# A change to a kernel

A Trainium2 kernel in Tile. Each change is traced through the code before it is run; then its result is given, and at the end why.

## The inputs

From the reference program:

~~~python
D_MODEL = 1024
BATCH = 1
SEQ = 2048
DEPTH = 1
PLE_DIM = 256
EPS = 1e-6
GM_WIDTH = 512
GM_GROUPS = 8
GM_CHUNK = 128
HG_HEADS = 4
HG_KEY = 128
HG_VAL = 128
HG_CHUNK = 64
HG_KW = HG_HEADS * HG_KEY
HG_VW = HG_HEADS * HG_VAL
IN_SPLITS = [GM_WIDTH, GM_WIDTH, HG_KW, HG_KW, HG_VW, HG_VW, D_MODEL, D_MODEL]
IN_COLS = sum(IN_SPLITS)
N_GROUPS = 4
EXP_PER_GROUP = 8
N_EXPERTS = N_GROUPS * EXP_PER_GROUP
TOP_K = 2
D_EXPERT = 512
MOE_BLOCK = 128
kernel_name = "hybrid_gmlp_hgrn2_hmoe_block"
_drawn_inputs = setup_inputs
def setup_inputs(seed: int = 0) -> dict:
    key = jax.random.key(seed)
    ks = jax.random.split(key, 24)
    def nrm(k, shape, scale):
        return jax.random.normal(k, shape, jnp.float32) * scale
    def gain(k, shape):
        return 1.0 + 0.05 * jax.random.normal(k, shape, jnp.float32)
    L = DEPTH
    return {
        "x": nrm(ks[0], (BATCH, SEQ, D_MODEL), 1.0),
        "p": nrm(ks[1], (DEPTH, BATCH, SEQ, PLE_DIM), 1.0),
        "g_mix": gain(ks[2], (L, D_MODEL)),
        "w_in": nrm(ks[3], (L, D_MODEL, IN_COLS), D_MODEL ** -0.5),
        "gm_ln_g": gain(ks[4], (L, GM_WIDTH)),
        "gm_ln_b": nrm(ks[5], (L, GM_WIDTH), 0.02),
        "gm_w_sp": nrm(ks[6], (L, GM_GROUPS, GM_CHUNK, GM_CHUNK), 0.1 * GM_CHUNK ** -0.5),
        "gm_b_sp": gain(ks[7], (L, GM_GROUPS, GM_CHUNK)),
        "w_up_a": nrm(ks[8], (L, GM_WIDTH, D_MODEL), GM_WIDTH ** -0.5),
        "hg_lb_param": gain(ks[9], (L + 1, HG_KW)),
        "hg_norm_g": gain(ks[10], (L, HG_VW)),
        "w_up_b": nrm(ks[11], (L, HG_VW, D_MODEL), HG_VW ** -0.5),
        "w_out": nrm(ks[12], (L, D_MODEL, D_MODEL), D_MODEL ** -0.5),
        "g_ffn": gain(ks[13], (L, D_MODEL)),
        "w_grp": nrm(ks[14], (L, D_MODEL, N_GROUPS), D_MODEL ** -0.5),
        "w_exp": nrm(ks[15], (L, D_MODEL, N_EXPERTS), D_MODEL ** -0.5),
        "w1": nrm(ks[16], (L, N_EXPERTS, D_MODEL, D_EXPERT), D_MODEL ** -0.5),
        "w3": nrm(ks[17], (L, N_EXPERTS, D_MODEL, D_EXPERT), D_MODEL ** -0.5),
        "w2": nrm(ks[18], (L, N_EXPERTS, D_EXPERT, D_MODEL), D_EXPERT ** -0.5),
        "g_ple": gain(ks[19], (L, D_MODEL)),
        "w_pg": nrm(ks[20], (L, D_MODEL, D_MODEL), D_MODEL ** -0.5),
        "w_ple": nrm(ks[21], (L, PLE_DIM, D_MODEL), PLE_DIM ** -0.5),
        "g_final": gain(ks[22], (D_MODEL,)),
    }
def setup_inputs(seed=0):
    import zlib
    import numpy as np
    out = dict(_drawn_inputs(seed))
    spreads = {}
    factors = {'gm_ln_g': 26.176, 'gm_ln_b': 42.9, 'hg_lb_param': 21.832, 'g_ple': 6.708}
    for name, (base, spread) in spreads.items():
        noise = np.random.default_rng([zlib.crc32(name.encode()), seed]).standard_normal(out[name].shape)
        drawn = base * np.exp(spread * noise) if base else spread * noise
        out[name] = __import__('jax').numpy.asarray(drawn.astype(out[name].dtype))
    for name, factor in factors.items():
        out[name] = (out[name] * factor).astype(out[name].dtype)
    return out
~~~

## The kernel

This version passes the check below. Parts that the changes do not touch are left out, as marked.

~~~python
from contextlib import ExitStack
import concourse.bass as bass
import concourse.tile as tile
from concourse import mybir
from concourse._compat import with_exitstack
from concourse.masks import make_identity
F32 = mybir.dt.float32
F32R = mybir.dt.float32r
BF16 = mybir.dt.bfloat16
I32 = mybir.dt.int32
U32 = mybir.dt.uint32
U8 = mybir.dt.uint8
AF = mybir.ActivationFunctionType
OP = mybir.AluOpType
AX = mybir.AxisListType
BUSY = [mybir.EngineType.PE, mybir.EngineType.Activation, mybir.EngineType.DVE]
QUEUED = [mybir.EngineType.Pool, mybir.EngineType.SP]
SYNC = mybir.DependencyInfo(mybir.DependencyClass.Sync, mybir.DependencyReason.DATA)
NOSYNC = mybir.DependencyInfo(mybir.DependencyClass.NoSync, mybir.DependencyReason.DATA)
PSUM = bass.MemoryType.PSUM
DRAM = bass.MemoryType.DRAM
T = 2048
D = 1024
KT = D // 128
NT = T // 128
TB = 512
NB = T // TB
MB = TB // 128
GW = 512
HW = 512
NH = 4
PLE = 256
NG = 4
EPG = 8
NE = 32
DE = 512
EPS = 1e-6
BIG = 1e30
GB = 7
RB = 3
UB = 30
SPL = 5
W2B = 8
HGRN = "forget0 R query0 R decay0 og0 R og20 forget1 R att0 query1 state0 decay1 og1 read0 R og21 forget2 R R R norm0 att1 query2 decay2 og2 state1 forget3 read1 R norm1 att2 og22 og3 query3 R state2 decay3 R G og23 att3 G read2 G state3 norm2 G read3 norm3"
PART = "n S P0 P1 h2 l2 h3 l3 T G P2 B0 X h4 l4 B1 h5 l5 x B2 h6 l6 y B3 h7 l7 P3 P4 Y v0 u0 m P5 v1 u1 P6 H0 L0 P7 H1 L1"
ORDER = [EPG * g + i for i in range(EPG) for g in (0, 1, 3, 2)]
EARLY = 4
E0 = 0, 0, 2, 2
LASTP = 2
POOLK = 7,
CUTS = 0, 512, 768, 1024
XB = 6
PB = 5
SB = 3
STEPS = "load+30 product+00 add+20 r add+21 r turn+20 product+01 sigmoid-11 squares+20 squares+21 mult-11 r plus-11 r squares-10 squares-11 sigmoid+00 hi+20 hi+21 r r r lo+20 r lo+21 r r mult+00 r plus+00 r store-20"
LAST1 = "product+00 product+01 product+02 sigmoid-11 r r r r r r r r r r r r store-20 mult-11 plus-11 squares-10 squares-11 scale-10 store-10 sigmoid+00 mult+00 plus+00 sigmoid+01 mult+01 plus+01"
LAST2 = "squares-10 gain-10 some-11 part-10 sigmoid-12 mult-12 plus-12 some-12 root-10 ends-10"
PGE = 3
FIRST = "load+00 W3 load+10 load+20 w0 w1 P0 w2 P1 w3 P2 w4 P3 w5 P4 P5 sig P6 add+00 add+01 turn+00 hi+00 lo+00 hi+01 lo+01 P7 w6 w7 product+00 add+10 add+11 turn+10 squares+00 squares+01 squares+10 squares+11 add+20 add+21 both hi+10 lo+10 hi+11 lo+11 product+01 turn+20 sigmoid+00 hi+20 lo+20 hi+21 lo+21 mult+00 plus+00 squares+20 squares+21 load+30 gfin"
POOLG = 3
FILL = "HHHHEFFFFFFFFF"
def bcast_rows(ap, n, parts=128):
    return bass.AP(tensor=ap.tensor, offset=ap.offset, ap=[[0, parts], [1, n]])
def token_rows(vec, tv, pgrp):
    vec.tensor_single_scalar(tv, tv, 1, op=OP.arith_shift_right)
    vec.tensor_scalar(tv, tv, 4.0, pgrp, op0=OP.mult, op1=OP.add)
@with_exitstack
def tile_hybrid_block(ctx: ExitStack, tc: tile.TileContext, a, out):
# ... lines 69 to 74 left out
    const = ctx.enter_context(tc.tile_pool(name="const", bufs=1))
    dram = ctx.enter_context(tc.tile_pool(name="dram", bufs=1, space=DRAM))
    h2_d = dram.tile([T * 4, D // 4], F32, name="h2_d")
    tab_d = dram.tile([(T + 128) * NE, 1], I32, name="tab_d")
    y_d = dram.tile([2 * T, D], F32, name="y_d")
    ple_d = [dram.tile([128, D], F32, name=f"ple_d{m}") for m in range(NT)]
    x1_d = [dram.tile([128, D], F32, name=f"x1_d{m}") for m in range(NT)]
    ps_a = ctx.enter_context(tc.tile_pool(name="ps_a", bufs=4, space=PSUM))
    ps_b = ctx.enter_context(tc.tile_pool(name="ps_b", bufs=4, space=PSUM))
    def mm():
        return ps_a.tile([128, 512], F32, name="pa")
    def px():
        return ps_b.tile([128, 512], F32, name="pb")
    ident = const.tile([128, 128], F32, name="ident")
    make_identity(nc, ident)
    eps = const.tile([128, 1], F32, name="eps")
    vec.memset(eps, EPS)
    gate = const.tile([128, NT, 2], F32, name="gate")
    counts = const.tile([1, NE], I32, name="counts")
    codes = const.tile([1, NG], I32, name="codes")
    gple = const.tile([128, KT], F32, name="gple")
    pgrp = const.tile([128, 1], F32, name="pgrp")
    plowf = const.tile([128, 1], F32, name="plowf")
    junk = const.tile([128, 512], BF16, name="junk")
    def after(ins, first):
        tc.add_manual_dep(ins.ins, first.ins.name, NOSYNC, reason="order on one engine")
    def in_order(done):
        prev = {}
        for ins in nc.cur_bb.bb.instructions[done:]:
            if ins.engine in prev:
                tc.add_manual_dep(ins, prev[ins.engine].name, NOSYNC, reason="order on one engine")
            prev[ins.engine] = ins
    def rsqrt(y, v, tmp, on_pool=False):
        vec.tensor_scalar(y.bitcast(I32), v.bitcast(I32), -0.5, 1597463007.0, op0=OP.mult, op1=OP.add)
        for _ in range(3):
            if on_pool:
                pool.tensor_tensor(tmp, y, y, op=OP.mult)
                pool.tensor_tensor(tmp, tmp, v, op=OP.mult)
                pool.tensor_scalar(tmp, tmp, -0.5, 1.5, op0=OP.mult, op1=OP.add)
                pool.tensor_tensor(y, y, tmp, op=OP.mult)
                continue
            vec.tensor_tensor(tmp, y, y, op=OP.mult)
            vec.scalar_tensor_tensor(tmp, tmp, -0.5, v, op0=OP.mult, op1=OP.mult)
            vec.scalar_tensor_tensor(y, tmp, 1.5, y, op0=OP.add, op1=OP.mult)
    def rms_scale(ss, n, pl, on_pool=False):
        rs = pl.tile([128, n], F32, name="rs")
        tmp = pl.tile([128, n], F32, name="tmp")
        tot = pl.tile([128, n], F32, name="tot")
        vec.tensor_tensor(tot, ss[:, :, 0], ss[:, :, 1], op=OP.add)
        vec.tensor_scalar(tot, tot, 1.0 / D, EPS, op0=OP.mult, op1=OP.add)
        rsqrt(rs, tot, tmp, on_pool)
        return rs
    with ExitStack() as fin, ExitStack() as route_ctx, ExitStack() as moe_ctx:
        mix_ctx = ExitStack()
        t2 = fin.enter_context(tc.tile_pool(name="t2", bufs=1))
        wple = t2.tile([128, 2, D], F32, name="wple")
        pT = t2.tile([128, 2, TB], F32, name="pT")
        pq = route_ctx.enter_context(tc.tile_pool(name="pq", bufs=1))
        mr = route_ctx.enter_context(tc.tile_pool(name="mr", bufs=1))
        rt = route_ctx.enter_context(tc.tile_pool(name="rt", bufs=1))
        sm = route_ctx.enter_context(tc.tile_pool(name="sm", bufs=2))
        wx = route_ctx.enter_context(tc.tile_pool(name="wx", bufs=8))
        r13 = [fin.enter_context(tc.tile_pool(name="r13a", bufs=4, side="right", reuse_waits="tile"))]
        gran = mix_ctx.enter_context(tc.tile_pool(name="gran", bufs=GB, side="right"))
        wraw = mix_ctx.enter_context(tc.tile_pool(name="wraw", bufs=RB, side="right"))
        mc = mix_ctx.enter_context(tc.tile_pool(name="mc", bufs=1, side="right"))
        wk = mix_ctx.enter_context(tc.tile_pool(name="wk", bufs=UB, side="right"))
        C = {}
        def u(name, dt=F32):
            return wk.tile([128, TB], dt, name=name, tag="u")
        def mcols(name, src, n):
            t = mc.tile([128, n], F32, name=name)
            nc.sync.dma_start(t, src.rearrange("(n p) -> p n", p=128))
            return t
        def wgran(src, n2, n3):
            raw = wraw.tile([128, n2, n3], F32, name="wraw", tag="wraw")
            C["gran"] = nc.sync.dma_start(raw, src)
            hi = gran.tile([128, n2, n3], F32R, name="whi", tag="whi")
            lo = gran.tile([128, n2, n3], F32R, name="wlo", tag="wlo")
# ... lines 154 to 160 left out
            return hi, lo
        def split(src):
            hi = u("hi", F32R)
            act.activation(hi, src, AF.Copy)
            lo = u("lo", F32R)
            vec.tensor_tensor(lo, src, hi.bitcast(F32), op=OP.subtract)
            return hi, lo
        def fm(w, c0, xs):
# ... lines 169 to 179 left out
            return ps
        def tm(w, c0, xs, between=None):
            n_k = w.shape[0] // 128
            wv = w.rearrange("(h k p) c -> h p k c", p=128, k=2)
# ... lines 184 to 199 left out
        mc.tile([128, 1024], F32, name="gap")
        def setup_hgrn():
            C["hng"] = mcols("hng", a["hg_norm_g"][0], NH)
            lbp = [mcols(f"lbp{i}", a["hg_lb_param"][i], NH) for i in range(2)]
            lbm = mc.tile([128, NH], F32, name="lbm")
# ... lines 205 to 210 left out
            C["lb"] = lb = mc.tile([128, NH], F32, name="lb")
            vec.tensor_tensor(lb, lbp[0], lbm, op=OP.mult)
            C["oml"] = oml = mc.tile([128, NH], F32, name="oml")
            vec.tensor_scalar(oml, lb, -1.0, 1.0, op0=OP.mult, op1=OP.add)
            C["moml"] = moml = mc.tile([128, NH], F32, name="moml")
            vec.tensor_scalar(moml, oml, -1.0, None, op0=OP.mult)
            ones = mc.tile([128, 128], F32, name="ones")
            vec.memset(ones, 1.0 / 128.0)
            C["ones"] = mc.tile([128, 128], F32R, name="onesr")
            vec.tensor_copy(C["ones"], ones)
            C["cmask"] = cmask = mc.tile([128, TB], F32, name="cmask")
# ... lines 222 to 228 left out
            C["amask"] = amask = mc.tile([128, 4, 128], U8, name="amask")
            vec.tensor_copy(amask, af)
            C["attm"] = [mc.tile([128, 4, 128], F32, name=f"attm{i}") for i in range(2)]
            C["qz"] = [mc.tile([128, TB], F32, name=f"qz{i}") for i in range(2)]
            for i in range(2):
                vec.memset(C["attm"][i], 0.0)
            C["S0"] = [[mc.tile([128, 128], F32, name=f"S0_{h}_{i}") for i in range(2)] for h in range(NH)]
            for h in range(NH):
                vec.memset(C["S0"][h][0], 0.0)
        def setup_gmlp():
            C["lng"] = mcols("lng", a["gm_ln_g"][0], 4)
            C["wspT"] = wspT = mc.tile([128, 8, 128], F32, name="wspT")
# ... lines 241 to 249 left out
            C["gmB"] = gmB = mc.tile([128, 4, 128], F32, name="gmB")
# ... lines 251 to 265 left out
        def setup_route():
            C["gffn"] = gffn = mr.tile([128, D], F32, name="gffn")
            after(nc.sync.dma_start(gffn, bcast_rows(a["g_ffn"][0], D)), C["gran"])
            C["wr"] = wr = mr.tile([128, KT, 100], F32R, name="wr")
# ... lines 270 to 273 left out
            C["gcol"] = gcol = mr.tile([128, KT], F32, name="gcol")
# ... lines 275 to 277 left out
            C["iota32"] = iota32 = mr.tile([128, NE], F32, name="iota32")
            pool.iota(iota32, pattern=[[1, NE]], base=0, channel_multiplier=0, allow_small_or_imprecise_dtypes=True)
            C["wt4"] = wt4 = mr.tile([128, MB, NG], F32, name="wt4")
            pool.iota(wt4, pattern=[[0, MB], [-1, NG]], base=NG, channel_multiplier=0,
                      allow_small_or_imprecise_dtypes=True)
            C["tokval"] = tokval = mr.tile([128, NT, 2], I32, name="tokval")
            pool.iota(tokval, pattern=[[256, NT], [1, 2]], base=0, channel_multiplier=2)
            C["before"] = before = mr.tile([128, 128], BF16, name="before")
# ... lines 286 to 288 left out
            C["onesb"] = onesb = mr.tile([128, 128], BF16, name="onesb")
            vec.memset(onesb, 1.0)
            C["acc"] = acc = mr.tile([128, NE], BF16, name="acc")
            vec.memset(acc, 0.0)
            C["bits"] = bits = mr.tile([1, 3, NE], F32, name="bits")
# ... lines 294 to 296 left out
            pidx = sm.tile([128, 1], I32, name="pidx")
            plow = sm.tile([128, 1], I32, name="plow")
# ... lines 299 to 308 left out
        def load_x(b):
            xs = []
            ss = sm.tile([128, MB, 2], F32, name="ss")
            for m in range(MB):
                r0 = b * TB + m * 128
                hs = []
                for c in range(2):
                    xt = wx.tile([128, TB], F32, name="xt", tag="xt")
# ... lines 317 to 327 left out
        def build_h(xs):
            h = []
            for k in range(KT):
# ... lines 331 to 334 left out
                if k % 2 == 0:
                    t = r13[0].tile([128, 4, TB], F32R, name="h", tag="w13")
# ... lines 337 to 343 left out
            def __init__(self, b, h, it, h_t):
                self.b, self.h, self.it, self.h_t = b, h, it, h_t
                self.hs = slice(h * 128, (h + 1) * 128)
            def col(self, n):
                return C[n][:, self.h:self.h + 1]
            def forget(self):
                ps = fm(w_in, 1536 + 128 * self.h, self.h_t)
                self.sf = u("sf")
                act.activation(self.sf, ps, AF.Sigmoid)
            def query(self):
                ps = fm(w_in, 1024 + 128 * self.h, self.h_t)
                self.qs = u("qs")
                act.activation(self.qs, ps, AF.Sigmoid)
                vec.tensor_tensor(self.qs, ps, self.qs, op=OP.mult)
            def og(self):
                self.pg = fm(w_in, 2560 + 128 * self.h, self.h_t)
            def og2(self):
                self.so = u("so")
                act.activation(self.so, self.pg, AF.Sigmoid)
# ... lines 363 to 407 left out
            def read(self):
                self.po = px()
                for m in range(MB):
                    o = self.po[:, m * 128:(m + 1) * 128]
                    pe.matmul(o, self.it[m][:, self.hs], self.am[:, m], start=m == 0, stop=False, skip_group_check=True)
                    for c in range(2):
                        pe.matmul(o[:, 64 * c:64 * c + 64], self.Ss[2 * m + c],
                                  self.z[:, 128 * m + 64 * c:128 * m + 64 * c + 64],
                                  start=False, stop=m == MB - 1 and c == 1, skip_group_check=True)
                self.oq = u("oq")
                act.activation(self.oq, self.po, AF.Square)
                self.sq = split(self.oq)
            def norm(self):
                pm = px()
                for i, part in enumerate(self.sq):
                    pe.matmul(pm, C["ones"], part, start=i == 0, stop=i == 1)
                rr = self.oq
                act.activation(rr, pm, AF.Ln, bias=eps)
                act.activation(rr, rr, AF.Exp, scale=-0.5)
                vec.tensor_tensor(rr, self.po, rr, op=OP.mult)
                vec.scalar_tensor_tensor(rr, rr, self.col("hng"), self.so, op0=OP.mult, op1=OP.mult)
                self.out = split(rr)
        def gmlp(h_t, ya):
# ... lines 431 to 444 left out
            mv = sm.tile([128, MB, 2], F32, name="mv")
            for m in range(MB):
                st = sm.tile([128, 6], F32, name="st")
                vec.bn_stats(st, vt[m])
                vec.bn_aggr(mv[:, m], st)
            vr = sm.tile([128, MB], F32, name="vr")
            vy = sm.tile([128, MB], F32, name="vy")
            vtmp = sm.tile([128, MB], F32, name="vtmp")
# ... lines 453 to 471 left out
        def gated(w_up, gate0, j, h_t, y):
            ps = fm(w_in, gate0 + 128 * j, h_t)
            s = u("sgate")
            act.activation(s, ps, AF.Sigmoid)
            ps = fm(w_up, 128 * j, y)
            vec.tensor_tensor(s, ps, s, op=OP.mult)
            return s
        scat = []
        def ple_rows(m4, raw):
            nc.sync.dma_start(raw, p_in[m4 * TB:m4 * TB + TB].rearrange("(m p) c -> p m c", p=128))
        def ple_turn(raw, to):
            for k in range(2):
                pp = px()
                for m in range(MB):
                    pe.transpose(pp[:, m * 128:(m + 1) * 128], raw[:, m, k * 128:(k + 1) * 128], ident)
                vec.tensor_copy(to[:, k], pp)
        def ple_tile(m, turned, o, cols=range(2)):
            for c in cols:
                cs = slice(512 * c, 512 * c + 512)
                ps = mm()
                for k in range(2):
                    pe.matmul(ps, turned[:, k, m * 128:(m + 1) * 128], wple[:, k, cs], start=k == 0, stop=k == 1)
                act.activation(o[:, cs], ps, AF.Copy)
        def load_x1(b):
            x1 = []
            for m in range(MB):
                r0 = b * TB + m * 128
                hs = []
                for c in range(2):
                    xr = wx.tile([128, TB], F32, name="x1l", tag="xt") if b + 1 == NB else u("x1")
                    nc.sync.dma_start(xr, x[r0:r0 + 128, 512 * c:512 * c + 512])
                    hs.append(xr)
                x1.append(hs)
            return x1
        def out_proj(b, mg, x1, ss, between):
            for cg in range(4):
                c = cg // 2
                ps = tm(a["w_out"][0], 256 * cg, mg, lambda: between(cg))
                for m in range(MB):
                    d = x1[m][c][:, (cg % 2) * 256:(cg % 2) * 256 + 256]
                    vec.tensor_tensor(d, d, ps[m // 2][:, (m % 2) * 256:(m % 2) * 256 + 256], op=OP.add)
                if cg % 2:
                    for m in range(MB):
                        mt = b * MB + m
                        (pool if b + 1 < NB or c == 0 else nc.sync).dma_start(x1_d[mt][:, 512 * c:512 * c + 512], x1[m][c])
                        act.activation(junk, x1[m][c], AF.Square, accum_out=ss[:, m, c:c + 1])
        def column(k, x1, new):
            pt = px()
            for m in range(MB):
                pe.transpose(pt[:, m * 128:(m + 1) * 128], x1[m][k // 4][:, (k % 4) * 128:(k % 4) * 128 + 128], ident)
            g = C["gcol"][:, k:k + 1]
            hi = new("hi", F32R)
            act.activation(hi, pt, AF.Copy, scale=g)
            lo = new("lo", F32R)
            vec.scalar_tensor_tensor(lo, pt, g, hi.bitcast(F32), op0=OP.mult, op1=OP.subtract)
            return hi, lo
        def logits(pl, k, part):
            hi, lo = part
            if k == 0:
                pe.matmul(pl[:100], C["wr"][:, k], hi, start=True, stop=False)
            pe.matmul(pl[:36], C["wr"][:, k, 0:36], lo, start=False, stop=False)
            if k:
                pe.matmul(pl[:100], C["wr"][:, k], hi, start=False, stop=k == KT - 1)
# ... lines 535 to 567 left out
        def route(b, pt, rs):
            L = rt.tile([128, MB, 36], F32, name="L")
# ... lines 570 to 572 left out
            gm = rt.tile([128, MB], F32, name="gm")
            vec.tensor_reduce(gm, gl, axis=AX.X, op=OP.max)
            gmb = gm[:, :, None].to_broadcast([128, MB, NG])
            gq = rt.tile([128, MB, NG], F32, name="gq")
            vec.tensor_tensor(gq, gl, gmb, op=OP.is_equal)
            vec.tensor_tensor(gq, gq, C["wt4"], op=OP.mult)
            gw = rt.tile([128, MB], F32, name="gw")
# ... lines 580 to 582 left out
            ep = rt.tile([128, MB, NE], F32, name="ep")
# ... lines 584 to 586 left out
            m8 = rt.tile([128, MB, 8], F32, name="m8")
            i8 = rt.tile([128, MB, 8], U32, name="i8")
# ... lines 589 to 591 left out
            ef = rt.tile([128, MB, 2], F32, name="ef")
            vec.tensor_copy(ef, i8[:, :, 0:2])
            oh = rt.tile([128, MB, 2, NE], F32, name="oh")
# ... lines 595 to 597 left out
            ab = rt.tile([128, MB, NE], BF16, name="ab")
# ... lines 599 to 606 left out
            rk = rt.tile([128, MB, 2], F32, name="rk")
# ... lines 608 to 611 left out
            ad = rt.tile([128, MB, 2], I32, name="ad")
# ... lines 613 to 623 left out
            ge = rt.tile([128, MB, NG], F32, name="ge")
# ... lines 625 to 627 left out
            pg = rt.tile([128, MB], F32, name="pg")
            vec.tensor_reduce(pg, ge, axis=AX.X, op=OP.add)
            vec.reciprocal(pg, pg)
            ed = rt.tile([128, MB], F32, name="ed")
# ... lines 632 to 634 left out
            er = rt.tile([128, MB], F32, name="er")
# ... lines 636 to 642 left out
        def u_pair():
            return [u("hx") for _ in range(2)]
        first = []
        def behind_rows(ld):
            for ins in first:
                tc.add_manual_dep(ld.ins, ins.ins.name, SYNC, reason="the rows come first")
        def load_expert(i):
            e = ORDER[i]
            w13, w2 = [], []
            for t in range(4):
                raw = r13[i % 2].tile([128, 2, 2, 512], F32, name="w13r", tag="w13")
# ... lines 654 to 660 left out
            for k in range(4):
                w2.append(rw.tile([128, D], F32, name="w2r", tag="w2", bufs=W2B))
# ... lines 663 to 671 left out
        for b in range(NB):
# ... lines 673 to 702 left out
            else:
                pturn = {1: pT, 2: pq.tile([128, 2, TB], F32, name="pT2"), 3: pT}
                praw = pq.tile([128, MB, PLE], F32, name="praw")
# ... lines 706 to 719 left out
            ss = sm.tile([128, MB, 2], F32, name="ss1")
            parts = []
            def columns(cg):
                if b + 1 == NB:
                    for _ in range(E0[cg]):
                        next(loading)
                    parts.extend(column(k, x1, u) for k in {2: range(4), 3: range(4, 6)}.get(cg, ()))
# ... lines 727 to 732 left out
        for _ in range(EARLY):
# ... lines 734 to 737 left out
        code = sm.tile([1, 3, NG], F32, name="code")
# ... lines 739 to 745 left out
        xe = moe_ctx.enter_context(tc.tile_pool(name="xe", bufs=1, side="right", reuse_waits="tile"))
        rw = moe_ctx.enter_context(tc.tile_pool(name="rw", bufs=1, side="right", reuse_waits="tile"))
        rh_ctx = ExitStack()
        rh = rh_ctx.enter_context(tc.tile_pool(name="rh", bufs=4, side="right", reuse_waits="tile"))
        pgraw = []
        def load_pg(k2, behind=None):
            t = r13[0].tile([128, 2, D], F32, name="pgraw", tag="w13")
            ld = nc.sync.dma_start(t, a["w_pg"][0, 256 * k2:256 * k2 + 256].rearrange("(k p) c -> p k c", p=128))
            if behind:
                after(ld, behind)
            pgraw.extend((t[:, 0], t[:, 1]))
        puts = []
        def load_table():
            for P in range(4):
                nc.sync.dma_start(tokidx[32 * P:32 * P + 32].rearrange("i (q e) -> i q e", e=NE),
                                  tab_d[0:192 * NE].rearrange("(q i e) o -> i q (e o)", i=32, e=NE))
            vec.tensor_copy(traw, tokidx)
            token_rows(vec, tokidx, pgrp)
        def gather(g, idx, e=0, step=1):
            for q in range(g.shape[1]):
                at = e + q * step
                ins = pool.indirect_dma_start(out=g[:, q], out_offset=None, in_=h2_d,
                                              in_offset=bass.IndirectOffsetOnAxis(ap=idx[:, at:at + 1], axis=0),
                                              bounds_check=4 * T - 1, oob_is_err=False)
            return ins
        def put(y, idx):
            n = D // y.shape[1]
            st = pool.indirect_dma_start(out=y_d.rearrange("r (q c) -> (r q) c", q=n),
                                         out_offset=bass.IndirectOffsetOnAxis(ap=idx, axis=0),
                                         in_=y, in_offset=None, bounds_check=2 * T * n - 1, oob_is_err=False)
            for o in puts:
                tc.declare_no_dep(st.ins, o.ins, reason="rows of other assignments")
            puts.append(st)
        def turn_rows(to, g):
            vec.transpose(to.rearrange("p k (q i) -> p k q i", i=32), g.rearrange("p q (k j) -> p k q j", j=32))
        class Expert:
            def __init__(self, i):
                self.e = ORDER[i]
                self.parts = {}
                self.py = []
            def fetch(self):
                if self.e not in ORDER[0:2]:
                    self.rows = xe.tile([128, 6, 256], F32, name="rows", tag="rows", bufs=2)
                return gather(self.rows, tokidx, self.e, NE)
            def empty(self):
                self.rows = xe.tile([128, 6, 256], F32, name="rows", tag="rows", bufs=2)
                pool.memset(self.rows, 0.0)
            def X(self):
                self.xr = xe.tile([128, KT, 192], F32, name="xr", tag="xr", bufs=2)
                turn_rows(self.xr, self.rows)
            def x(self):
                self.xhi = xl.tile([128, KT, 128], F32R, name="xhi", tag="xhi", bufs=2)
                act.activation(self.xhi, self.xr[:, :, 0:128], AF.Copy)
            def y(self):
                self.xlo = xl.tile([128, KT, 128], F32R, name="xlo", tag="xlo", bufs=2)
                vec.tensor_tensor(self.xlo, self.xr[:, :, 0:128], self.xhi.bitcast(F32), op=OP.subtract)
            def raw(self, k):
                return self.w13[k] if k < KT else self.w2[k - KT].rearrange("p (n c) -> p n c", n=2)
            def hi(self, k):
                t = xe.tile([128, 2, 512], F32R, name="ehi", tag="ehi", bufs=SPL)
                act.activation(t, self.raw(k), AF.Copy)
                self.parts[k] = t, None
            def lo(self, k):
                hi = self.parts[k][0]
                t = xe.tile([128, 2, 512], F32R, name="elo", tag="elo", bufs=SPL)
                vec.tensor_tensor(t, self.raw(k), hi.bitcast(F32), op=OP.subtract)
                self.parts[k] = hi, t
            def P(self, k):
                if k == 0:
                    self.ph = [mm() for _ in range(2)]
                hi, lo = self.parts.pop(k)
                for w, xp in ((hi, self.xhi), (lo, self.xhi), (hi, self.xlo)):
                    for n in range(2):
                        pe.matmul(self.ph[n], xp[:, k], w[:, n], start=k == 0 and w is hi and xp is self.xhi,
                                  stop=k == KT - 1 and xp is self.xlo)
            def S(self):
                self.g = xl.tile([128, 512], F32, name="g", tag="g", bufs=1)
                act.activation(self.g, self.ph[0], AF.Silu)
                vec.tensor_tensor(self.g, self.ph[1], self.g, op=OP.mult)
            def T(self):
                self.pt = px()
                for j in range(4):
                    pe.transpose(self.pt[:, 128 * j:128 * j + 128], self.g[:, 128 * j:128 * j + 128], ident)
            def G(self):
                self.ghi = xl.tile([128, 256], F32R, name="ghi", tag="ghi", bufs=1)
                act.activation(self.ghi, self.pt[:, 0:256], AF.Copy)
                self.glo = xl.tile([128, 256], F32R, name="glo", tag="glo", bufs=1)
                vec.tensor_tensor(self.glo, self.pt[:, 0:256], self.ghi.bitcast(F32), op=OP.subtract)
                self.gt = xl.tile([128, 256], F32, name="gt", tag="gt", bufs=1)
                act.activation(self.gt, self.pt[:, 256:512], AF.Copy)
            def B(self, k):
                if k == 0:
                    self.py = [px() for _ in range(2)]
                js = slice(128 * (k % 2), 128 * (k % 2) + 128)
                if k < 2:
                    hi, lo = self.parts.pop(KT + k)
                    pairs = [(self.ghi, hi), (self.ghi, lo), (self.glo, hi)]
                else:
                    pairs = [(self.gt, self.raw(KT + k))]
                for i, (g, w) in enumerate(pairs):
                    for c in range(2):
                        pe.matmul(self.py[c], g[:, js], w[:, c], start=k == 0 and i == 0, stop=k == 3)
            def Y(self):
                y = xe.tile([128, D], F32, name="y", tag="y", bufs=2)
                for c in range(2):
                    act.activation(y[:, 512 * c:512 * c + 512], self.py[c], AF.Copy)
                put(y, yi[:, self.e:self.e + 1])
            def some(self, s):
                pa, pt, pz = px(), px(), px()
                for k in range(KT):
                    for q in range(4):
                        pe.matmul(pa[32 * q:32 * q + 32, 0:256], self.xr[:, k, 128 + 32 * s:160 + 32 * s],
                                  self.w13[k][:, :, 128 * q:128 * q + 128], start=k == 0, stop=k == KT - 1,
                                  skip_group_check=True)
                t = xl.tile([128, 128], F32, name="sg", tag="sg", bufs=2)
                act.activation(t, pa[:, 0:128], AF.Silu)
                vec.tensor_tensor(t, pa[:, 128:256], t, op=OP.mult)
                pe.transpose(pt[:, 0:128], t, ident)
                st = xl.tile([128, 128], F32, name="st", tag="sg", bufs=2)
                vec.tensor_copy(st, pt[:, 0:128])
                for k in range(4):
                    for q in range(4):
                        pe.matmul(pz[32 * q:32 * q + 32, 0:256], st[:, 32 * k:32 * k + 32],
                                  self.w2[k][:, 256 * q:256 * q + 256], start=k == 0, stop=k == 3,
                                  skip_group_check=True)
                yz = xl.tile([128, 256], F32, name="yz", tag="yz", bufs=1)
                act.activation(yz, pz[:, 0:256], AF.Copy)
                put(yz, ym[s][:, self.e:self.e + 1])
            def rest(self):
                e = self.e
                n = nc.values_load(counts[0:1, e:e + 1], min_val=0, max_val=T)
                with tc.For_i(192, n, 128) as r:
                    tv = xe.tile([128, 4], I32, name="tvd", tag="tvd", bufs=1)
                    for q in range(4):
                        pool.dma_start(
                            tv[32 * q:32 * q + 32],
                            tab_d[bass.ds(r * NE, 128 * NE)].rearrange("(q i e) o -> i e (q o)", q=4, i=32)[:, e])
                    yv = xe.tile([128, 1], I32, name="yvd", tag="yvd", bufs=1)
                    for q in range(4):
                        vec.tensor_copy(yv[32 * q:32 * q + 32], tv[32 * q:32 * q + 32, q:q + 1])
                    token_rows(vec, tv, pgrp)
                    gx = xe.tile([128, 4, 256], F32, name="gx", tag="y", bufs=2)
                    vec.memset(gx, 0.0)
                    gather(gx, tv)
                    xt = xe.tile([128, KT, 128], F32, name="xt", tag="y", bufs=2)
                    turn_rows(xt, gx)
                    ph = [mm() for _ in range(2)]
                    for k in range(KT):
                        for n in range(2):
                            pe.matmul(ph[n], xt[:, k], self.w13[k][:, n], start=k == 0, stop=k == KT - 1)
                    t = xl.tile([128, 512], F32, name="rg", tag="yz", bufs=1)
                    act.activation(t, ph[0], AF.Silu)
                    vec.tensor_tensor(t, ph[1], t, op=OP.mult)
                    pt = px()
                    for j in range(4):
                        pe.transpose(pt[:, 128 * j:128 * j + 128], t[:, 128 * j:128 * j + 128], ident)
                    vec.tensor_copy(t, pt)
                    py = [px() for _ in range(2)]
                    for k in range(4):
                        for c in range(2):
                            pe.matmul(py[c], t[:, 128 * k:128 * k + 128], self.w2[k][:, 512 * c:512 * c + 512],
                                      start=k == 0, stop=k == 3)
                    yr = xe.tile([128, D], F32, name="yr", tag="y", bufs=2)
                    for c in range(2):
                        act.activation(yr[:, 512 * c:512 * c + 512], py[c], AF.Copy)
                    put(yr, yv)
        def ple():
            for m4 in range(1, NB):
                if m4 == 3:
                    ple_turn(praw, pturn[3])
                for m in range(MB):
                    o = xe.tile([128, 2, 512], F32R, name="po", tag="elo", bufs=SPL)
                    o = o.rearrange("p n c -> p (n c)").bitcast(F32)
                    ple_tile(m, pturn[m4], o)
                    nc.sync.dma_start(ple_d[m4 * MB + m], o)
                    yield
        def h_pair():
            t = rh.tile([128, 2, 512], F32, name="hxp", tag="rh")
            return [t[:, 0], t[:, 1]]
        fill = ple()
        ex = [Expert(i) for i in range(NE)]
        for x0 in ex[0:2]:
            x0.empty()
        yi = xe.tile([128, NE], I32, name="yi")
        ym = [xe.tile([128, NE], I32, name=f"ym{j}") for j in range(2)]
        traw, tokidx = (xe.tile([128, 6 * NE], I32, name=n) for n in ("traw", "tokidx"))
# ... lines 932 to 944 left out
        for _ in fill:
# ... lines 946 to 948 left out
        r13.append(moe_ctx.enter_context(tc.tile_pool(name="r13b", bufs=4, side="right", reuse_waits="tile")))
        xl = moe_ctx.enter_context(tc.tile_pool(name="xl", bufs=1, reuse_waits="tile"))
        codes_r, loads = [], []
        def skip(label, code, bit, engines):
            tc.mark_branch_hint_location(label, (code & bit) // bit, engines=engines)
        def load(src, top):
            done = len(nc.cur_bb.bb.instructions)
            n = nc.values_load(src, min_val=0, max_val=top)
            loads.extend(nc.cur_bb.bb.instructions[done:])
            return n
        done = len(nc.cur_bb.bb.instructions)
        for k in range(2):
            ex[0].hi(k)
            ex[0].lo(k)
        ex[0].X()
        ex[0].x()
        ex[0].y()
        in_order(done)
        for g in range(NG):
            codes_r.append(load(codes[0:1, g:g + 1], 8 ** EPG - 1))
        with tc.manual_schedule():
            for i in range(NE + 1):
                was, now, then = (ex[j] if 0 <= j < NE else None for j in (i - 1, i, i + 1))
                if then:
                    then.w13, then.w2 = list(load_expert(i + 1))[-1]
                    if i == 0:
                        first.clear()
                elif now:
# ... lines 977 to 979 left out
                    praw = xe.tile([128, MB, PLE], F32, name="praw0", tag="rows", bufs=2)
                    ple_rows(0, praw)
                if i + 2 < NE:
                    ex[i + 2].fetch()
                if now is None:
                    ple_turn(praw, pT)
                for word in PART.split():
                    name, k = word[0], int(word[1:] or 0)
                    if name in "STGBY":
                        if was:
                            getattr(was, name)(*([k] if name == "B" else []))
                    elif name in "HLXxy":
                        if then:
                            getattr(then, {"H": "hi", "L": "lo"}.get(name, name))(*([k] if name in "HL" else []))
                    elif now and name in "nm":
                        code, bit = codes_r[now.e // EPG], 8 ** (now.e % EPG)
                        skip(f"more{i}", code, bit, {"n": QUEUED, "m": BUSY}[name])
                    elif now:
                        if name in "vu":
                            k += KT
                        getattr(now, {"h": "hi", "l": "lo", "v": "hi", "u": "lo"}.get(name, name))(k)
                if now:
                    with tc.If((code & bit) != 0, preferred_fallthrough_block=True, label=f"more{i}"):
                        skip(f"most{i}", code, 2 * bit, BUSY[:1])
                        now.some(0)
                        with tc.If((code & 2 * bit) != 0, preferred_fallthrough_block=True, label=f"most{i}"):
                            skip(f"beyond{i}", code, 4 * bit, BUSY[:1])
                            now.some(1)
                            with tc.If((code & 4 * bit) != 0, preferred_fallthrough_block=True, label=f"beyond{i}"):
                                now.rest()
        moe_ctx.close()
        wg_p = fin.enter_context(tc.tile_pool(name="wg_p", bufs=1, side="right", reuse_waits="tile"))
        fp = fin.enter_context(tc.tile_pool(name="fp", bufs=3, side="right", reuse_waits="tile"))
        fs = fin.enter_context(tc.tile_pool(name="fs", bufs=4, side="right", reuse_waits="tile"))
        gfin = fs.tile([128, D], F32, name="gfin", bufs=1)
        y_v = y_d.rearrange("(m p j) d -> m p j d", p=128, j=2)
        class Tile:
            def __init__(self, mt):
                self.mt = mt
                self.xt = fp.tile([128, D], F32, name="xt", bufs=XB)
                nc.sync.dma_start(self.xt, x1_d[mt])
                self.yt = fp.tile([128, 2, D], F32, name="yt", bufs=2)
                self.load = nc.sync.dma_start(self.yt, y_v[mt])
                if mt >= MB:
                    self.pt = fp.tile([128, D], F32, name="pt", bufs=PB)
                    nc.sync.dma_start(self.pt, ple_d[mt])
                self.ps, self.sg = [], {}
                ends = CUTS if mt + 1 == NT else (0, 512, D)
                self.cs = [slice(*e) for e in zip(ends, ends[1:])]
                self.ws = [e.stop - e.start for e in self.cs]
            def add(self, j):
                vec.scalar_tensor_tensor(self.xt, self.yt[:, j], gate[:, self.mt, j:j + 1], self.xt,
                                         op0=OP.mult, op1=OP.add)
            def squares(self, c):
                if c == 0:
                    self.ss = fs.tile([128, 4], F32, name="ss", bufs=6)
                act.activation(junk, self.xt[:, 512 * c:512 * c + 512], AF.Square, accum_out=self.ss[:, c:c + 1])
            def some(self, c):
                act.activation(junk[:, 0:self.ws[c]], self.xt[:, self.cs[c]], AF.Square, accum_out=self.ss[:, c:c + 1])
            def scale(self, n):
                for _ in scales([self]):
                    pass
            def part(self, n):
                v = self.ss[:, 3:4]
                vec.tensor_scalar(v, self.ss[:, 0:1], self.ss[:, 1:2], 1.0 / D, op0=OP.add, op1=OP.mult)
                vec.tensor_scalar(v, v, EPS, None, op0=OP.add)
            def root(self, n):
                v, y, tmp = (fs.tile([128, 1], F32, name=name, bufs=6) for name in ("rv", "ry", "rt"))
                vec.scalar_tensor_tensor(v, self.ss[:, 2:3], 1.0 / D, self.ss[:, 3:4], op0=OP.mult, op1=OP.add)
                rsqrt(y, v, tmp)
                self.rs = y
            def turn(self, n):
                self.hhi = fp.tile([128, KT, 128], F32R, name="hhi")
                self.hlo = fp.tile([128, KT, 128], F32R, name="hlo")
                self.pp = []
                for k2 in range(2):
                    pp = px().rearrange("p (k c) -> p k c", k=4)
                    for k4 in range(4):
                        k = 4 * k2 + k4
                        pe.transpose(pp[:, k4], self.xt[:, k * 128:(k + 1) * 128], ident)
                    self.pp.append(pp)
            def hi(self, k2):
                act.activation(self.hhi[:, 4 * k2:4 * k2 + 4], self.pp[k2], AF.Copy)
            def lo(self, k2):
                ks = slice(4 * k2, 4 * k2 + 4)
                vec.tensor_tensor(self.hlo[:, ks], self.pp[k2], self.hhi[:, ks].bitcast(F32), op=OP.subtract)
            def product(self, c):
                cs = self.cs[c]
                ps = mm()[:, 0:self.ws[c]]
                for k in range(KT):
                    hi, lo = wpg[k]
                    pe.matmul(ps, self.hhi[:, k], hi[:, cs], start=k == 0, stop=False)
                    pe.matmul(ps, self.hhi[:, k], lo[:, cs], start=False, stop=False)
                    pe.matmul(ps, self.hlo[:, k], hi[:, cs], start=False, stop=k == KT - 1)
                self.ps.append(ps)
            def sigmoid(self, c):
                self.sg[c] = fp.tile([128, 512], F32, name="sg", bufs=SB)[:, 0:self.ws[c]]
                act.activation(self.sg[c], self.ps[c], AF.Sigmoid, scale=self.rs)
            def mult(self, c):
                vec.tensor_tensor(self.sg[c], self.sg[c], (self.pt if self.mt >= MB else done[self.mt])[:, self.cs[c]],
                                  op=OP.mult)
            def plus(self, c):
                o = self.xt[:, self.cs[c]]
                vec.tensor_tensor(o, o, self.sg[c], op=OP.add)
            def gain(self, n):
                vec.tensor_tensor(self.xt[:, 0:512], self.xt[:, 0:512], gfin[:, 0:512], op=OP.mult)
            def ends(self, n):
                cs = slice(0, 512), slice(512, D)
                act.activation(self.xt[:, cs[0]], self.xt[:, cs[0]], AF.Copy, scale=self.rs)
                vec.scalar_tensor_tensor(self.xt[:, cs[1]], self.xt[:, cs[1]], self.rs, gfin[:, cs[1]],
                                         op0=OP.mult, op1=OP.mult)
                for c in cs:
                    nc.sync.dma_start(out_r[self.mt * 128:(self.mt + 1) * 128, c], self.xt[:, c])
            def store(self, n):
                vec.scalar_tensor_tensor(self.xt, self.xt, self.rs, gfin, op0=OP.mult, op1=OP.mult)
                pool.dma_start(out_r[self.mt * 128:(self.mt + 1) * 128], self.xt)
        def scales(ts):
            n = len(ts)
            v, y, tmp = (fs.tile([128, n], F32, name=name, bufs=6) for name in ("rv", "ry", "rt"))
# ... lines 1099 to 1114 left out
        def step(mt, word):
# ... lines 1116 to 1124 left out
            elif word[0] == "w":
                k = int(word[1:])
                hi = wg_p.tile([128, D], F32R, name=f"pghi{k}")
                lo = wg_p.tile([128, D], F32R, name=f"pglo{k}")
# ... lines 1129 to 1137 left out
            elif word[0] == "P":
                m, c = divmod(int(word[1:]), 2)
                if c == 0:
                    done.append(fp.tile([128, D], F32, name="pt", bufs=PB))
# ... lines 1142 to 1149 left out
        begun = len(nc.cur_bb.bb.instructions)
# ... lines 1151 to 1159 left out
_INS = ["x", "p", "g_mix", "w_in", "gm_ln_g", "gm_ln_b", "gm_w_sp", "gm_b_sp", "w_up_a", "hg_lb_param",
        "hg_norm_g", "w_up_b", "w_out", "g_ffn", "w_grp", "w_exp", "w1", "w3", "w2", "g_ple", "w_pg",
        "w_ple", "g_final"]
def kernel(**inputs):
# ... lines 1164 to 1168 left out
    for name in _INS:
        arr = np.ascontiguousarray(inputs[name])
        arrays[f"in_{name}_dram"] = arr
        aps[name] = nc.dram_tensor(f"in_{name}_dram", arr.shape, mybir.dt.from_np(arr.dtype),
                                   kind="ExternalInput").ap()
    o = nc.dram_tensor("out_0_dram", (1, T, D), F32, kind="ExternalOutput").ap()
# ... lines 1175 to 1179 left out
~~~

## The check

Each version is built for the chip and then run in the instruction-level simulator with its race detector on. The run must end, and the outputs must be finite and agree with the reference within bounds. A version can fail by a data race, a semaphore race, a deadlock, NaN or inf, wrong values, a read of memory that it has not written, or a refusal by the build. The simulator fills memory that was never written with NaN and refuses most reads of bytes that still belong to an earlier tile. Tile gives a tile its slot at its first write; tiles of one tag take their slots in the order in which the code first writes them, while other ready work may be reordered; a deadlock over slots is found when the kernel is built.

## Change 1, to the kernel above

~~~diff
--- before.py
+++ after.py
@@ -42,7 +42,9 @@
 SPL = 5
 W2B = 8
 HGRN = "forget0 R query0 R decay0 og0 R og20 forget1 R att0 query1 state0 decay1 og1 read0 R og21 forget2 R R R norm0 att1 query2 decay2 og2 state1 forget3 read1 R norm1 att2 og22 og3 query3 R state2 decay3 R G og23 att3 G read2 G state3 norm2 G read3 norm3"
-PART = "n S P0 P1 h2 l2 h3 l3 T G P2 B0 X h4 l4 B1 h5 l5 x B2 h6 l6 y B3 h7 l7 P3 P4 Y v0 u0 m P5 v1 u1 P6 H0 L0 P7 H1 L1"
+BEGIN = "P0 h2 l2 P1"
+GAPS = "h2 P0 l2", "P1"
+PART = "n h3 T G l3 P2 B0 X h4 l4 B1 h5 l5 x B2 h6 l6 y B3 h7 l7 P3 P4 Y v0 u0 m P5 v1 u1 P6 H0 L0 P7 H1 L1 S"
 ORDER = [EPG * g + i for i in range(EPG) for g in (0, 1, 3, 2)]
 EARLY = 4
 E0 = 0, 0, 2, 2
@@ -782,6 +784,7 @@
             def __init__(self, i):
                 self.e = ORDER[i]
                 self.parts = {}
+                self.kept = {}
                 self.py = []
             def fetch(self):
                 if self.e not in ORDER[0:2]:
@@ -801,18 +804,21 @@
                 vec.tensor_tensor(self.xlo, self.xr[:, :, 0:128], self.xhi.bitcast(F32), op=OP.subtract)
             def raw(self, k):
                 return self.w13[k] if k < KT else self.w2[k - KT].rearrange("p (n c) -> p n c", n=2)
+            def split(self, name, k):
+                return self.kept.get((name, k)) or xe.tile([128, 2, 512], F32R, name=name, tag=name, bufs=SPL)
+            def keep(self, ks):
+                self.ph = [mm() for _ in range(2)]
+                self.kept = {(name, k): self.split(name, k) for k in ks for name in ("ehi", "elo")}
             def hi(self, k):
-                t = xe.tile([128, 2, 512], F32R, name="ehi", tag="ehi", bufs=SPL)
+                t = self.split("ehi", k)
                 act.activation(t, self.raw(k), AF.Copy)
                 self.parts[k] = t, None
             def lo(self, k):
                 hi = self.parts[k][0]
-                t = xe.tile([128, 2, 512], F32R, name="elo", tag="elo", bufs=SPL)
+                t = self.split("elo", k)
                 vec.tensor_tensor(t, self.raw(k), hi.bitcast(F32), op=OP.subtract)
                 self.parts[k] = hi, t
             def P(self, k):
-                if k == 0:
-                    self.ph = [mm() for _ in range(2)]
                 hi, lo = self.parts.pop(k)
                 for w, xp in ((hi, self.xhi), (lo, self.xhi), (hi, self.xlo)):
                     for n in range(2):
@@ -850,7 +856,7 @@
                 for c in range(2):
                     act.activation(y[:, 512 * c:512 * c + 512], self.py[c], AF.Copy)
                 put(y, yi[:, self.e:self.e + 1])
-            def some(self, s):
+            def some(self, s, gaps):
                 pa, pt, pz = px(), px(), px()
                 for k in range(KT):
                     for q in range(4):
@@ -860,9 +866,11 @@
                 t = xl.tile([128, 128], F32, name="sg", tag="sg", bufs=2)
                 act.activation(t, pa[:, 0:128], AF.Silu)
                 vec.tensor_tensor(t, pa[:, 128:256], t, op=OP.mult)
+                next(gaps, None)
                 pe.transpose(pt[:, 0:128], t, ident)
                 st = xl.tile([128, 128], F32, name="st", tag="sg", bufs=2)
                 vec.tensor_copy(st, pt[:, 0:128])
+                next(gaps, None)
                 for k in range(4):
                     for q in range(4):
                         pe.matmul(pz[32 * q:32 * q + 32, 0:256], st[:, 32 * k:32 * k + 32],
@@ -966,7 +974,23 @@
         in_order(done)
         for g in range(NG):
             codes_r.append(load(codes[0:1, g:g + 1], 8 ** EPG - 1))
+        def do(x, words):
+            for word in words.split():
+                name, k = word[0], int(word[1:] or 0)
+                if name in "vu":
+                    k += KT
+                name = {"h": "hi", "v": "hi", "H": "hi", "l": "lo", "u": "lo", "L": "lo"}.get(name, name)
+                getattr(x, name)(*([k] if word[1:] else []))
+        def gaps(x, words, label, code, bit):
+            for i, some in enumerate(words):
+                if x:
+                    do(x, some)
+                if i == len(words) - 1:
+                    skip(label, code, bit, BUSY[:1])
+                yield
         with tc.manual_schedule():
+            ex[0].keep(())
+            do(ex[0], BEGIN)
             for i in range(NE + 1):
                 was, now, then = (ex[j] if 0 <= j < NE else None for j in (i - 1, i, i + 1))
                 if then:
@@ -984,29 +1008,28 @@
                 if now is None:
                     ple_turn(praw, pT)
                 for word in PART.split():
-                    name, k = word[0], int(word[1:] or 0)
-                    if name in "STGBY":
-                        if was:
-                            getattr(was, name)(*([k] if name == "B" else []))
-                    elif name in "HLXxy":
-                        if then:
-                            getattr(then, {"H": "hi", "L": "lo"}.get(name, name))(*([k] if name in "HL" else []))
-                    elif now and name in "nm":
-                        code, bit = codes_r[now.e // EPG], 8 ** (now.e % EPG)
-                        skip(f"more{i}", code, bit, {"n": QUEUED, "m": BUSY}[name])
-                    elif now:
-                        if name in "vu":
-                            k += KT
-                        getattr(now, {"h": "hi", "l": "lo", "v": "hi", "u": "lo"}.get(name, name))(k)
+                    if word in "nm":
+                        if now:
+                            code, bit = codes_r[now.e // EPG], 8 ** (now.e % EPG)
+                            skip(f"more{i}", code, bit, {"n": QUEUED, "m": BUSY}[word])
+                        continue
+                    x0 = was if word[0] in "TGBY" else then if word[0] in "HLXxy" else now
+                    if x0:
+                        do(x0, word)
+                if then:
+                    then.keep((2,))
+                    begun = dict(then.parts)
                 if now:
-                    with tc.If((code & bit) != 0, preferred_fallthrough_block=True, label=f"more{i}"):
-                        skip(f"most{i}", code, 2 * bit, BUSY[:1])
-                        now.some(0)
+                    with tc.If((code & bit) != 0, preferred_fallthrough_block=True, label=f"more{i}") as more:
+                        now.some(0, gaps(then, GAPS, f"most{i}", code, 2 * bit))
                         with tc.If((code & 2 * bit) != 0, preferred_fallthrough_block=True, label=f"most{i}"):
-                            skip(f"beyond{i}", code, 4 * bit, BUSY[:1])
-                            now.some(1)
+                            now.some(1, gaps(None, GAPS, f"beyond{i}", code, 4 * bit))
                             with tc.If((code & 4 * bit) != 0, preferred_fallthrough_block=True, label=f"beyond{i}"):
                                 now.rest()
+                    if then:
+                        then.parts = begun
+                        with more.Else():
+                            do(then, BEGIN)
         moe_ctx.close()
         wg_p = fin.enter_context(tc.tile_pool(name="wg_p", bufs=1, side="right", reuse_waits="tile"))
         fp = fin.enter_context(tc.tile_pool(name="fp", bufs=3, side="right", reuse_waits="tile"))
~~~

### Trace

1. Hunks in order.
- Constants: `PART` loses `P0 P1 h2 l2` and moves `S` to its end. `BEGIN` and `GAPS` are new.
- `Expert.__init__`: adds `kept`.
- `split`, `keep`, `hi`, `lo`, `P`: the `ph` pair (PSUM pool `ps_a`, 4 bufs) and the `ehi`/`elo` tiles of k=2 (pool `xe`, `SPL = 5`) are made in `keep`. `P` no longer makes `ph`.
- `some`: takes a generator and calls `next(gaps, None)` twice.
- `do` and `gaps`: new drivers. `ex[0].keep(())` and `do(ex[0], BEGIN)` run before the loop.
- Loop: new dispatch, then `then.keep((2,))`, then the If with `then`'s work inside it, and an Else with `BEGIN`.

2. Dispatch. `do` passes an argument exactly when `word[1:]` is non-empty. `B0` gives `B(0)`; `S`, `T`, `G`, `Y`, `X`, `x` and `y` get none. `v0` and `u0` add KT=8 before the name becomes `hi` or `lo`, giving k=8. `H0` goes to `then.hi(0)`. `word in "nm"` catches only `n` and `m`. `S` is not in "TGBY" or "HLXxy", so it goes to `now`; formerly it went to `was` one trip later. `code` and `bit` are bound at `n`, the first word, before the If uses them. Each word reaches the right expert.

3. Coverage of k over trips. ex[0]: parts 0 and 1 come from the earlier `ex[0].hi(k)`/`ex[0].lo(k)`, and xhi and xlo from `x` and `y`. `BEGIN` pops 0, makes 2, pops 1. Trip 0 then runs h3, P2 through P7 and `S`. ex[1] gets H0 L0 H1 L1 in trip 0 and either the If or the Else afterwards. Trip 31 has `then=None`: no `keep`, no Else, and `gaps(None, ...)` emits only hints. Trip 32 has only `was=ex[31]`: T, G, B0 to B3, Y; its `S` ran at the end of trip 31. Each k is multiplied once on every path.

4. Does tracing both branches spoil the dictionary? Before the If, `begun = dict(then.parts)` is {0,1}. The If body runs `h2 P0 l2` and then `P1`, leaving {2}. `then.parts = begun` restores {0,1} for Else, and `BEGIN` again ends at {2}. `split` returns `self.kept.get((name, k))`, so both branches put the same two tiles into parts[2]. `l2` reads `self.parts[k][0]`, set by `h2` in the same branch. P2 of the next trip therefore reads bytes written on either path. In `keep` the comprehension calls `self.split` while `kept` is still empty, so fresh tiles are made. The `or` takes a tile object as true; nothing printed gives it a false value.

5. Does the generator really emit the work in the If? The first `next` emits `h2 P0 l2`, the second emits `P1` and the hint; both are in `some(0, ...)`, outside the `most` If, so they run whenever `more` is taken. `some(1, ...)` passes None, so nothing is repeated. The `most` hint still precedes its If, and `beyond` likewise.

6. Accumulation. `P` has `start=k == 0 and w is hi and xp is self.xhi`, so P0 in whichever branch runs opens both `ph` banks. P1 follows in the same branch, and P2 to P7 accumulate. Could matmuls between them clear the bits? `some` writes pa, pt and pz in `ps_b`, and `rest` writes its own `mm()` pair. The Trainium skill's PSUM page states that `first_mm` clears only the bank of the output; each [128,512] F32 tile is a whole 2 KiB bank. The group stays intact.

7. Slots of `ps_a`. At the If, `now.ph` has been read by `S`, the last word of PART. `then.ph` takes two slots at its first write in the If. `rest` then needs two more: 2+2=4, while `now.ph` can be released because `S` is earlier in program order and does not depend on anything in the branch. Had `S` stayed at the head of the next trip, the need would be 6; the move of `S` closes this. Outside the If only `now.ph` and `then.ph` exist, 4 in all.

8. Slots of `ehi`/`elo`, `SPL=5`. At the end of trip i the live tiles are now.8, now.9, then.0 and then.1: 4. In the If, `h2` precedes P0: 5, full but available. `l2` comes after P0. In Else, P0 comes first, so 4. Next trip: h3 makes was.8, was.9, 2, 3 = 4. P2 frees 2. B0 and h4 give 9, 3, 4; B1 drops 9; h5, h6 and h7 bring 3 to 7 = 5. P3 and P4 leave 5, 6, 7; v0 makes 4; P5 and v1 make 6, 7, 8, 9; P6 and H0 make 7, 8, 9, 0; P7 and H1 make 8, 9, 0, 1. No request needs a sixth slot, so no cycle forms here. Order of first writes: the k=2 tiles are created at `keep` after H1 and first written next, before h3, in line with creation.

9. Slots of `g` (bufs=1). `S` of trip i writes `g` after `T` of `was` read the older one in that same trip. `G` reads `pt`, not `g`. One slot is enough. `ps_b`: `T` and `B` tiles of `was` end at `Y`, before `some` asks for three of four. `sg` (bufs=2) keeps t and st; nothing in `GAPS` uses that tag.

10. Is a conditional first write ordered against the slot's earlier tenant in the other branch? `ehi` 2 in Else is written by ACT into a slot PE read earlier, and `ph` in Else is written by PE into banks earlier read by ACT and DVE. Tile records dependencies on tiles and draws waits; both branches name the same tile objects. That the wait is also drawn in Else is the builder's part and is not printed. The same tiles are first written in both branches and used after the If, so the two paths must agree about address. The passing code's `some` and `rest` show conditional reads of `xr` and `w13`, but show no conditional write of a tile read afterwards, so this form is new. No printed line shows a missing wait.

11. Inputs read in the branches. `h2` and `l2` read `then.w13[2]`, loaded at the trip's head from `load_expert(i + 1)` (partly left out) into `r13[(i+1) % 2]`. `some` and `rest` read `now.w13` in the other pool. The next load into that other pool follows the If in program order. `xhi` and `xlo` of `then` (bufs=2) were written at `x` and `y`, and the next writer is two experts later.

12. Else placement. `more.Else()` follows the If with only the Python line `then.parts = begun` between them, so it directly follows. The hints at `n` and `m` name the same label. Operand types and engines of the moved calls are unchanged: ACT and DVE write SBUF, PE writes PSUM. No tag changes size or bufs.

13. Names. `split` as a method does not replace the closure `split(src)`, which its users call bare. `begun` is reassigned to an integer after the loop; `x0` is only a loop temporary. `gaps` inside `some` is the parameter.

14. Weighing. Arithmetic, coverage and slot counts close. The riskiest new access is `ph` and the k=2 parts first written in one of two alternative branches and read after the join; `keep`, called outside the If, together with `then.parts = begun` closes its naming and contents. What remains is the builder's handling of waits across If and Else. The forecast is a pass.

Verdict before the run: it passes the check (chance of passing: 75 in 100).

### Result

The version passed the check. It also gave the right result on a Trainium2 chip.

## Why change 1 passed

A near version deadlocked:

~~~text
DeadlockException: Deadlock detected!
Tile ehi_14476 (needed by I-14480, BassTileConditionalBlock from kernel.py::1023) is waiting for a slot of tag 'ehi' (without tag= or offset=, a tile's tag is its name) of pool 'xe' (bufs=5); only 4 of that tag's slots are held (by ehi_14428, ehi_14447, ehi_14457, ehi_14467), but this control-flow block can't start until as many are free as its body uses.
If the tiles on a line above must be live at the same time, raise bufs= for their tag or give some of them another tag.
  line 1198, in kernel: with tile.TileContext(nc) as tc:
~~~

From that version to this one:

~~~diff
--- before.py
+++ after.py
@@ -43,7 +43,7 @@
 W2B = 8
 HGRN = "forget0 R query0 R decay0 og0 R og20 forget1 R att0 query1 state0 decay1 og1 read0 R og21 forget2 R R R norm0 att1 query2 decay2 og2 state1 forget3 read1 R norm1 att2 og22 og3 query3 R state2 decay3 R G og23 att3 G read2 G state3 norm2 G read3 norm3"
-BEGIN = "P0 h2 l2 P1 h3 l3"
-GAPS = "h2 P0 l2", "h3 l3 P1"
-PART = "n T G P2 B0 X h4 l4 B1 h5 l5 x B2 h6 l6 y B3 h7 l7 P3 P4 Y v0 u0 m P5 v1 u1 P6 H0 L0 P7 H1 L1 S"
+BEGIN = "P0 h2 l2 P1"
+GAPS = "h2 P0 l2", "P1"
+PART = "n h3 T G l3 P2 B0 X h4 l4 B1 h5 l5 x B2 h6 l6 y B3 h7 l7 P3 P4 Y v0 u0 m P5 v1 u1 P6 H0 L0 P7 H1 L1 S"
 ORDER = [EPG * g + i for i in range(EPG) for g in (0, 1, 3, 2)]
 EARLY = 4
@@ -1018,5 +1018,5 @@
                         do(x0, word)
                 if then:
-                    then.keep((2, 3))
+                    then.keep((2,))
                     begun = dict(then.parts)
                 if now:
~~~

The tightest place is the `ehi`/`elo` count at the `more` block, with `SPL = 5`. When trip i reaches the If, four `ehi` tiles are live: parts 8 and 9 of `now`, which wait for `B0` and `B1` of the next trip, and parts 0 and 1 of `then`, read by `P0` and `P1` inside the block. The message states the rule: a control-flow block "can't start until as many are free as its body uses". Parts 0 and 1 are read in the block itself, so their slots do not become free for it.

`then.keep((2,))` with `BEGIN = "P0 h2 l2 P1"` lets the body first write one new `ehi` and one `elo`: 4+1=5, which fits. The part-3 tile is first written by `h3` after the block, when parts 0 and 1 are used up.

The near version had `then.keep((2, 3))` and `h3 l3` in `BEGIN` and `GAPS`: two new tiles, 4+2=6. Its message agrees: four held, `ehi_14476` waiting. Which parts the four numbered tiles are is likely 8, 9, 0 and 1; the message does not say. Program order inside the branch (P0 before `h2` in `BEGIN`) does not help, since the block reserves at its start.

The trace in hindsight. Step 8 decided it, with the right count of four live and a fifth for `h2`. It lacks the rule that the block needs its body's slots free at the start. "In Else, P0 comes first, so 4" is false by that rule: the block holds 0, 1, 8, 9 and needs one more, so 5 either way. Step 7's 2+2=4 for `ps_a` also holds under the rule, with `now.ph` freed by `S`. Step 10 left open the waits on first writes in two branches; the simulator and chip runs both passed, so no wait was missing on the paths they took. Its remark that `some` and `rest` show no conditional write of a tile read afterwards is false: both `put` rows into `y_d`, a DRAM tile that `Tile` reads later through `y_v`. What is new is that an SBUF or PSUM tile's first write stands in a branch and its reader after the join. Step 11 leaned on `load_expert`, partly left out.

To carry over. When work is moved into a Tile If or Else, count, for each tag of which the block uses no more tiles than `bufs`, the slots held at the block's start plus all tiles first written in the body, without crediting slots held at the start that only reads inside the block would free.
